# A change to a kernel

A Trainium2 kernel in Tile. Each change is traced through the code before it is run; then its result is given, and at the end why.

## The inputs

From the reference program:

~~~python
D_MODEL = 1024
BATCH = 1
SEQ = 1024
DEPTH = 2
DEC_BATCH = 8
DEC_SEQ = 8
PAST_LEN = 8192
PAGE_SIZE = 128
N_MIXERS = 2
CONV_WIDTH = 3
D_CONV = D_MODEL
N_HEADS = 8
QK_NOPE = 128
QK_ROPE = 64
QK_HEAD = QK_NOPE + QK_ROPE
V_HEAD = 128
KV_LORA = D_MODEL // 4
Q_LORA = 3 * D_MODEL // 8
D_MLA = N_HEADS * V_HEAD
ROPE_THETA = 10000.0
N_MEM = 256
MEM_HEADS = 4
MEM_HEAD_DIM = 128
D_MEM = MEM_HEADS * MEM_HEAD_DIM
D_BRANCH_CONV = D_CONV + D_MEM
D_BRANCH_MLA = D_MLA + D_MEM
CONV_SPLITS = [D_CONV, 2 * D_CONV, 3 * D_CONV, 3 * D_CONV + D_MEM]
MLA_SPLITS = [Q_LORA, Q_LORA + KV_LORA, Q_LORA + KV_LORA + QK_ROPE, Q_LORA + KV_LORA + QK_ROPE + D_MEM]
EPS = 1e-6
SM_SCALE = QK_HEAD ** -0.5
MEM_SCALE = MEM_HEAD_DIM ** -0.5
Q_BLOCK = 128
KV_BLOCK_PAGES_MAX = 16
kernel_name = 'hybrid_shortconv_mla_memory_step'
~~~

## The kernel

This version passes the check below. Parts that the changes do not touch are left out, as marked.

~~~python
import numpy as np
MANUAL = False
import concourse.bass as bass
from concourse import mybir
F = mybir.dt.float32
R = mybir.dt.float32r
I32 = mybir.dt.int32
BF = mybir.dt.bfloat16
PSUM = bass.MemoryType.PSUM
DRAM = bass.MemoryType.DRAM
AF = mybir.ActivationFunctionType
ALU = mybir.AluOpType
# ... lines 13 to 15 left out
NP = 1024
NS = 64
NT = NP + NS
DB = 8
DS = 8
NPG = 64
NPOOL = 640
# ... lines 23 to 29 left out
MLAG = 2
# ... lines 31 to 46 left out
KL = list(range(6, 12)) + list(range(6))
NATB = 4
RECB = 2
# ... lines 50 to 71 left out
        self.p0, self.np, self.sample, self.chunks, self.side = p0, np_, sample, chunks, side
        self.T = np_ + (NS if sample else 0)
        self.tiles = [(128 * i, 128) for i in range(np_ // 128)] + ([(np_, NS)] if sample else [])
# ... lines 75 to 80 left out
def build(nc, tc, I, O):
    A, V, G, T, S = nc.scalar, nc.vector, nc.gpsimd, nc.tensor, nc.sync
    def pool(name, bufs=1, side=None, space=None):
# ... lines 84 to 91 left out
    class Pools:
        def __init__(self, side=None):
            self.open, self.side = [], side
        def new(self, name, bufs=1):
# ... lines 96 to 101 left out
        def close(self, n=None):
            n = len(self.open) if n is None else n
            for _ in range(n):
                self.open.pop().__exit__(None, None, None)
    base = Pools()
    NB = {"v": V, "g": G}[NBE]
# ... lines 108 to 116 left out
    def pst(tag, name):
        return psx.tile([128, 512], F, tag=tag, name=name, bufs=2 if tag == "s" else 1)
    vec = pc.tile([128, NV], F, name="vec")
    S.dma_start(out=vec, in_=I["vec"])
    ident = pc.tile([128, 128], F, name="ident")
    ones = pc.tile([128, 128], F, name="ones")
    G.memset(ones, 1.0)
# ... lines 124 to 130 left out
    def consts():
        S.dma_start(out=ident, in_=I["ident"])
        S.dma_start(out=stc, in_=I["stc"])
        S.dma_start(out=rows, in_=I["rows"][:, 0:RMK].broadcast_to([128, RMK]))
        S.dma_start(out=cmask, in_=I["cmask"])
        G.tensor_copy(idb, ident)
        G.tensor_copy(cmb, cmask)
        G.tensor_tensor(out=gq, in0=vcol(VGQ), in1=vcol(VGK), op=ALU.mult)
# ... lines 139 to 152 left out
    def split(h, l, src, he="a", le="v"):
        if he == "a":
            A.activation(h, src, AF.Copy)
        else:
            V.tensor_copy(h, src)
        sub(V if le == "v" else G, l, src, h)
    def mm3(out, wh, wl, xh, xl, first, last):
        T.matmul(out, wh, xh, start=first, stop=False)
        T.matmul(out, wh, xl, start=False, stop=False)
        T.matmul(out, wl, xh, start=False, stop=last)
    cnt = [0]
    sm = {}
    def rsqrt_(p, out, v, shape):
        cnt[0] += 1
        t = p.tile(shape, F, tag="rsq", name=f"rsq{cnt[0]}")
        P = shape[0]
        t, out, v = t[0:P], out, v
        V.tensor_scalar(out=out.bitcast(I32), in0=v.bitcast(I32), scalar1=-0.5, scalar2=float(0x5F3759DF), op0=ALU.mult, op1=ALU.add)
        for _ in range(3):
# ... lines 172 to 174 left out
    def stat_r(p, sqs, tiles, n, tag, eps=EPS, keep=None):
        nt = len(tiles)
        ps = pst("x", "stat" + tag)
# ... lines 178 to 188 left out
    def bcast_tok(p, r, tiles, Tn, tag):
        out = []
        for b0 in range(0, len(tiles), 4):
            ts = tiles[b0:b0 + 4]
            ps = pst("s" if len(tiles) > 4 else "x", "bc" + tag)
# ... lines 194 to 200 left out
    def split_g(h, l, x, c):
        A.activation(h, x, AF.Copy, scale=vcol(c))
        V.scalar_tensor_tensor(out=l, in0=x, scalar=vcol(c), in1=h.bitcast(F), op0=ALU.mult, op1=ALU.subtract)
# ... lines 204 to 206 left out
    def norm_T(pt, x, gcol, tiles, Tn, xH, xL, tag, le="g", ae=None, load=None):
        acc = pt.tile([128, Tn], F, name="sqa" + tag, tag="sqa")
        A.activation(acc, x[:, 0, :], AF.Square)
        for k in range(1, 8):
# ... lines 211 to 213 left out
            if ae and SQB[k % 2] == "g":
                G.tensor_tensor(out=sq, in0=x[:, k, :], in1=x[:, k, :], op=ALU.mult)
# ... lines 216 to 220 left out
    def norm_T2(pt, xk, acc, gcol, tiles, Tn, xH, xL, tag, le="g"):
# ... lines 222 to 232 left out
    class Stream:
        def __init__(self, pr, ph, srcs, ncol, tag, le="g", he="a", bufs=2, rbufs=None):
            self.pr, self.ph, self.srcs, self.n, self.tag, self.le, self.he, self.bufs = pr, ph, srcs, ncol, tag, le, he, bufs
            self.rbufs = rbufs or bufs
            self.raw, self.hl = {}, {}
            self.nl = self.nsp = 0
        def load_part(self, j, n):
            if j == 0:
                self.raw[0] = self.pr.tile([128, self.n], F, name="wr" + self.tag, tag="wr", bufs=self.rbufs)
                self.nl = 1
            c = slice(j * self.n // n, (j + 1) * self.n // n)
            S.dma_start(out=self.raw[0][:, c], in_=self.srcs[0][:, c])
        def load_to(self, i):
            while self.nl <= min(i, len(self.srcs) - 1):
# ... lines 247 to 250 left out
                self.raw[self.nl] = t
                self.nl += 1
        def parts(self):
# ... lines 254 to 256 left out
            t = self.raw.pop(self.nsp)
# ... lines 258 to 266 left out
        def get(self, i):
            self.hl.pop(i - 1, None)
# ... lines 269 to 279 left out
    def mem_kv(side=None):
        P = Pools(side)
        pp = P.new("mkv")
        x = pp.tile([128, 8, 256], F, name="memx")
        ws = Stream(pp, pp, [I["memw"][l, u] for l in range(2) for u in range(4)], 2048, "m", *M_ENG, rbufs=MRB)
        warm = pp.tile([128, 2], F, name="warm")
        A.activation(warm, ones[:, 0:2], AF.Copy)
        for j in range(4):
            S.dma_start(out=x[:, 2 * j:2 * j + 2, :], in_=I["memT"][:, 2 * j:2 * j + 2, :])
# ... lines 289 to 309 left out
        for l in range(2):
            gk = pp.tile([128, 128], F, name="gk", tag="gk")
            S.dma_start(out=gk, in_=I["rows"][:, RMK + 128 * l:RMK + 128 * (l + 1)].broadcast_to([128, 128]))
# ... lines 313 to 315 left out
            for u in range(4):
                wh, wl = ws.get(4 * l + u)
                pss = [mmt() for _ in range(2)]
# ... lines 319 to 325 left out
                for m, ps in enumerate(pss):
                    if u < 2:
                        V.tensor_copy(kn[m][:, 2 * u:2 * u + 2, :], ps[:, 0:256].rearrange("p (h d) -> p h d", h=2))
                        for h in range(2):
                            sc = pp.tile([128, 128], F, name="kscr", tag="kscr")
                            A.activation(sc, ps[:, h * 128:(h + 1) * 128], AF.Square, accum_out=ssq[:, 4 * m + 2 * u + h:4 * m + 2 * u + h + 1])
                    else:
                        A.activation(vt[m][:, (u - 2) * 256:(u - 1) * 256], ps[:, 0:256], AF.Copy, scale=sm["memn"][1][:, m:m + 1])
# ... lines 334 to 349 left out
                if u == 2:
                    kT = pp.tile([128, 4, 256], F, name="mkT", tag="mkT")
                    for m in range(2):
                        ps = pst("x", "mkt")
                        for h in range(4):
                            T.transpose(ps[:, h * 128:(h + 1) * 128], kn[m][:, h, :], ident)
                        A.activation(kT[:, :, m * 128:(m + 1) * 128], ps.rearrange("p (h t) -> p h t", h=4), AF.Copy, scale=vcol(VMQ + l))
# ... lines 357 to 365 left out
    def mem_part(l, g, pp, ws, qi, xH, xL, ydst, done, pq, rb=None, fill=None):
        nt = g.np // 128
        yd = {}
        if g.sample:
            QZ = pq.tile([128, 8, 160], F, name="mQZ")
            SQ = pq.tile([128, 2, 128], F, name="mSQ")
            G.memset(QZ, 0.0)
            sm["mem"] = QZ, SQ, yd
        def qpart(h, d):
# ... lines 375 to 382 left out
            for c0, n in g.chunks:
# ... lines 384 to 391 left out
                if m < n:
                    A.activation(QZ[:, :, 40 * h:40 * h + 8], ps[:, m:n].rearrange("p (b t) -> p b t", t=8), AF.Copy, scale=vcol(VMQ + l))
# ... lines 394 to 401 left out
            for j, (c0, n) in enumerate(g.chunks):
                ps = mmt()
                fm(ps, n, w, 8, xH, xL, c0)
                if j == 0:
                    st = pst("x", "mst")
# ... lines 407 to 417 left out
        def soft(d):
            d["P"] = []
            for i in range(0, nt, 2):
                ps = mmt("msc")
                for j in range(2):
                    c = slice((i + j) * 128, (i + j + 1) * 128)
                    mm3(ps[:, j * 256:(j + 1) * 256], d["qH"][:, c], d["qL"][:, c], d["kH"][:, 0:256], d["kL"][:, 0:256], True, True)
                yield 0.7
                mx = pp.tile([128, 2], F, name="mmx", tag="mmx", bufs=2)
                nb = pp.tile([128, 2], F, name="mnb", tag="mnb", bufs=2)
                ls = pp.tile([128, 2], F, name="mls", tag="mls", bufs=2)
                V.tensor_reduce(out=mx, in_=ps.rearrange("p (h m) -> p h m", h=2), axis=AX.X, op=ALU.max)
                V.scalar_tensor_tensor(out=nb, in0=mx, scalar=-1.0, in1=d["rs"][:, i:i + 2], op0=ALU.mult, op1=ALU.mult)
                pt = pp.tile([128, 2, 256], F, name="mP", tag="mP", bufs=2)
                for j in range(2):
                    A.activation(pt[:, j, :], ps[:, j * 256:(j + 1) * 256], AF.Exp, bias=nb[:, j:j + 1], scale=d["rs"][:, i + j:i + j + 1], accum_out=ls[:, j:j + 1])
# ... lines 434 to 437 left out
        def pvpart(d):
            h = d["h"]
            H, L = [pp.tile([128, 2, g.np], R, name=f"mPT{x}", tag=f"mPT{x}") for x in "HL"]
            for i in range(0, nt, 2):
                ps = pst("x", "mtr")
# ... lines 443 to 450 left out
            for c0 in range(0, g.np, 384):
                n = min(384, g.np - c0)
                y = mmt("my")
                for kb in range(2):
                    c = slice(256 + kb * 128, 256 + (kb + 1) * 128)
# ... lines 456 to 467 left out
        for _ in range(FILL if fill else 0):
            yield next(fill)
        yield from pvpart(prev)
    def samples(l, g, pp, nb):
        QZ, SQ, yd = sm["mem"]
        kv = []
        def load(n):
            while len(kv) <= min(n, 15):
# ... lines 476 to 478 left out
                S.dma_start(out=t, in_=I["cvm" if isv else "ckm"][l, 4 * gg + b].rearrange("p a f -> p (a f)"))
# ... lines 480 to 482 left out
        for gg in range(2):
            st = pst("x", "sst")
# ... lines 485 to 497 left out
            mx = pp.tile([128, 1], F, name="smx", tag="smx")
            V.tensor_reduce(out=mx, in_=ps[:, 0:256], axis=AX.X, op=ALU.max)
            V.scalar_tensor_tensor(out=mx, in0=mx, scalar=-1.0, in1=r, op0=ALU.mult, op1=ALU.mult)
            pt = pp.tile([128, 256], F, name="smp", tag="smp")
            ls = pp.tile([128, 1], F, name="sml", tag="sml")
            A.activation(pt, ps[:, 0:256], AF.Exp, bias=mx, scale=r, accum_out=ls)
# ... lines 504 to 506 left out
            tp = pst("s", "smt")
# ... lines 508 to 518 left out
            A.activation(yo, ps, AF.Copy)
            yield SY
            tp = pst("s", "smu")
# ... lines 522 to 530 left out
    def silu2(p, out, ps, n, rb=None):
# ... lines 532 to 535 left out
        A.activation(t[:, 0:n], ps[:, 0:n], AF.Tanh, scale=0.5)
        V.scalar_tensor_tensor(out=out, in0=t[:, 0:n], scalar=1.0, in1=ps[:, 0:n], op0=ALU.add, op1=ALU.mult)
    hist = pc.tile([128, 8, 2], F, name="hist")
    G.memset(hist, 0.0)
# ... lines 540 to 551 left out
    def in0(g, xH, xL, ytile, done, pq, last=None):
        P = Pools(g.side)
# ... lines 554 to 556 left out
        ws = Stream(pw, pw, [I["wi0"][u] for u in order], 1024, "i0", *(A_ENG if g.sample else W_ENG))
# ... lines 558 to 565 left out
        def conv(cb, u0, pp):
# ... lines 567 to 569 left out
            G.tensor_copy(vb[:, 0:2], hist[:, cb, :])
            if g.sample:
                vs = vb[:, 2 + g.np:].rearrange("p (b w) -> p b w", w=10)
                G.tensor_copy(vs[:, :, 0:2], stc[:, cb])
            for c0, n, ps in prod(u0):
                yield 0.01 * n
                A.activation(u[:, c0:c0 + n], ps[:, 0:n], AF.Copy)
# ... lines 577 to 584 left out
            if g.sample:
                parts.append((cv[:, g.np:].rearrange("p (b t) -> p b t", t=8), [vs[:, :, j:j + 8] for j in range(3)]))
                G.tensor_copy(newc[:, cb, 2:18].rearrange("p (b w) -> p b w", w=2), vs[:, :, 8:10])
                G.tensor_copy(hist[:, cb, :], vb[:, g.np:g.np + 2])
            else:
                G.tensor_copy(newc[:, cb, 0:2], vb[:, g.np:g.np + 2])
            for o, vv in parts:
                cw = [vcol(VCW + 3 * cb + j) for j in range(3)]
# ... lines 593 to 600 left out
            y = ytile(cb)
# ... lines 602 to 604 left out
            done(cb, y)
        half = 4 if g.sample else HB
        for cb in range(half):
            yield from conv(cb, 4 * cb, pp)
# ... lines 609 to 625 left out
        for cb in range(half, 8):
            if cb == 7 and last:
                last()
            yield from conv(cb, 8 + 4 * cb, pp)
# ... lines 630 to 640 left out
    def out0(g, get, xsrc, acc, keep, px=None, held=None, wpre=()):
        P = Pools(g.side)
# ... lines 643 to 645 left out
        def weights():
            p = P.new("p2w" + str(g.p0))
            ws = Stream(p, p, [I["wo0"][u][:, 768 * j:768 * (j + 1)] for u in range(8) for j in ((1, 0) if px and u == 7 else (0, 1))], 768, "o0", *(A_ENG if g.sample else W_ENG), bufs=2)
            ws.raw.update(enumerate(wpre))
# ... lines 650 to 663 left out
        for oc in range(8):
            xr = pp.tile([128, g.T], F, name="xr", tag="yld" if px else "xr", bufs=RXB if px else 2)
            S.dma_start(out=xr, in_=xsrc[:, oc, :])
            pss = [mmt() for _ in g.chunks]
            ks = KL if held is not None and oc == 7 else list(range(12))
            for j in range(2):
                wh, wl = ws.get(2 * oc + j)
                cp = list(zip(g.chunks, pss))
                kj = ks[6 * j:6 * j + 6]
                for k, ((c0, n), ps) in ([(k, c) for k in kj for c in cp] if oc == 0 or ks is KL else [(k, c) for c in cp for k in kj]):
                    kk = k % 6
                    mm3(ps[:, 0:n], wh[:, kk * 128:(kk + 1) * 128], wl[:, kk * 128:(kk + 1) * 128], yH[YB[k]][:, c0:c0 + n], yL[YB[k]][:, c0:c0 + n], k == ks[0], k == ks[-1])
# ... lines 676 to 697 left out
    def rope(p, out, src, cc, ss, m, nh, tag):
        t1 = p.tile([128, nh, 64], F, name="rp1" + tag, tag="rp1")
        t2 = p.tile([128, nh, 64], F, name="rp2" + tag, tag="rp2")
        cb = cc.rearrange("p (o f) -> p o f", o=1).broadcast_to([m, nh, 64])
        sb = ss.rearrange("p (o f) -> p o f", o=1).broadcast_to([m, nh, 64])
        V.tensor_tensor(out=t1[0:m], in0=src, in1=cb, op=ALU.mult)
        G.tensor_tensor(out=t2[0:m], in0=src, in1=sb, op=ALU.mult)
        V.tensor_tensor(out=out[:, :, 0:32], in0=t1[0:m, :, 0:32], in1=t2[0:m, :, 32:64], op=ALU.subtract)
        V.tensor_tensor(out=out[:, :, 32:64], in0=t2[0:m, :, 0:32], in1=t1[0:m, :, 32:64], op=ALU.add)
    def in1_kv(g, ws, pp, xH, xL, rb):
        wh = pp.tile([128, 8, 320], R, name="wnh")
        wl = pp.tile([128, 8, 320], R, name="wnl")
        def wnat(k):
            for kk in (k, k + 1):
                wr = pp.tile([128, 320], F, name="wnr", tag="wnr", bufs=2)
                S.dma_start(out=wr, in_=I["wi1n"][:, kk, :])
# ... lines 714 to 717 left out
        if g.sample:
            cs9 = pp.tile([128, 2, 64], F, name="cs9")
            S.dma_start(out=cs9[:, 0, :], in_=I["cos"][:, 8, :])
            S.dma_start(out=cs9[:, 1, :], in_=I["sin"][:, 8, :])
        for k in range(3):
# ... lines 723 to 735 left out
            if g.sample:
                G.tensor_copy(cqs[:, k, :], cq[:, g.np:g.T])
        wnat(6)
        V.scalar_tensor_tensor(out=acc, in0=acc1[g], scalar=EPS * 384 / D, in1=acc, op0=ALU.mult, op1=ALU.add)
# ... lines 740 to 747 left out
        V.tensor_scalar(out=ev, in0=xv, scalar1=EPS, scalar2=None, op0=ALU.mult)
        for c0, n, ps in bcast_tok(pp, xr, g.tiles, g.T, "n"):
            A.activation(rb[:, c0:c0 + n], ps[:, 0:n], AF.Copy)
        for i, (c0, m) in enumerate(g.tiles):
# ... lines 752 to 758 left out
            A.activation(scr[0:m], ps[0:m, 0:256], AF.Square, accum_out=s1[0:m])
            A.activation(scr[0:m, 0:64], ps[0:m, 256:320], AF.Square, scale=xr[0:m, i:i + 1], accum_out=sskp[0:m, gi:gi + 1])
# ... lines 761 to 763 left out
            ct = ckvs if m < 128 else pp.tile([128, 256], F, name="ckn", tag="ckn", bufs=2)
            V.scalar_tensor_tensor(out=ct[0:m], in0=ps[0:m, 0:256], scalar=r1[0:m], in1=rows[0:m, RCKV:RCKV + 256], op0=ALU.mult, op1=ALU.mult)
            kg = pp.tile([128, 1, 64], F, name="kg", tag="kg", bufs=2)
            kr = pp.tile([128, 1, 64], F, name="kr", tag="kr", bufs=2)
            V.scalar_tensor_tensor(out=kg[0:m, 0, :], in0=ps[0:m, 256:320], scalar=xr[0:m, i:i + 1], in1=rows[0:m, RKPE:RKPE + 64], op0=ALU.mult, op1=ALU.mult)
            cs = (cosp[:, i, :], sinp[:, i, :]) if m == 128 else (cs9[0:m, 0, :], cs9[0:m, 1, :])
            rope(pp, kr[0:m], kg[0:m], cs[0], cs[1], m, 1, "k")
            if m == 128:
                S.dma_start(out=O["ckv"][gi * 128:(gi + 1) * 128, :], in_=ct)
                S.dma_start(out=O["kpe"][gi * 128:(gi + 1) * 128, :], in_=kr.rearrange("p o f -> p (o f)"))
            else:
                S.dma_start(out=O["ckvs"], in_=ct)
                S.dma_start(out=O["kpes"], in_=kr[0:m].rearrange("p o f -> p (o f)"))
            tp = pst("x", "ckt")
            for cb in range(2):
                T.transpose(tp[:, cb * 128:cb * 128 + m], ct[0:m, cb * 128:(cb + 1) * 128], ident[0:m, 0:m])
            T.transpose(tp[0:64, 256:256 + m], kr[0:m, 0, :], ident[0:m, 0:m])
            src = tp[:, 0:256].rearrange("p (c t) -> p c t", c=2)[:, :, 0:m]
            if m == 128:
                ckT = pp.tile([128, 2, 128], F, name="ckT", tag="ckT", bufs=2)
                kpT = pp.tile([64, 128], F, name="kpT", tag="kpT", bufs=2)
                A.activation(ckT, src, AF.Copy)
                A.activation(kpT, tp[0:64, 256:256 + m], AF.Copy)
                S.dma_start(out=d_ck[:, :, gi * 128:(gi + 1) * 128], in_=ckT)
                S.dma_start(out=d_kp[:, gi * 128:(gi + 1) * 128], in_=kpT)
            else:
                A.activation(ckvsT, src, AF.Copy)
                A.activation(kpesT, tp[0:64, 256:256 + m], AF.Copy)
            yield 3.3
    def in1_mem(g, ws, pp, xH, xL, pq, rb):
        def done(h, y):
            S.dma_start(out=d_ym[h, :, g.p0:g.p0 + g.np], in_=y[:, 0:g.np])
        if g.sample:
            yield from mem_part(1, g, pp, ws, 3, xH, xL, lambda h: pq.tile([128, g.T], F, name=f"ym{h}"), done, pq, rb)
        else:
            yield from mem_part(1, g, pp, ws, 3, xH, xL, lambda h: pp.tile([128, g.T], F, name="ym", tag="ym", bufs=2), done, None, rb)
    def in1_z(g, N, ws, pp, xH, xL, rb):
        for h in range(8):
            if h == PREH and not g.sample:
                mla_load(N.new("pre"))
            w = ws.get(11 + h)
            s2 = pp.tile([128, g.T], F, name="z1", tag="z1", bufs=2)
            for c0, n in g.chunks:
                ps = mmt()
                fm(ps, n, w, 8, xH, xL, c0)
                yield 0.01 * n
                silu2(pp, s2[:, c0:c0 + n], ps, n, rb[:, c0:c0 + n])
            S.dma_start(out=d_s2[h, :, g.p0:g.p0 + g.np], in_=s2[:, 0:g.np])
            if g.sample:
                G.tensor_copy(s2s[:, h, :], s2[:, g.np:g.T])
    def rope_tab(p, i0, n):
        t = p.tile([128, 2, n, 64], F, name="rtab", tag="rtab")
        S.dma_start(out=t[:, 0], in_=I["cos"][:, i0:i0 + n, :])
        S.dma_start(out=t[:, 1], in_=I["sin"][:, i0:i0 + n, :])
        return t[:, 0], t[:, 1]
    def samp_prep():
        RP = Pools("right")
        pk = RP.new("sk")
# ... lines 822 to 829 stand in the diff
        I2 = pk.tile([128, NS], F, name="I2")
        S.dma_start(out=I2, in_=I["i2"])
        PTi = pk.tile([1, DB * NPG], I32, name="PTi")
        sm["ptload"] = S.dma_start(out=PTi, in_=I["pt"]).ins
        IX = pk.tile([128, DB * NPG // 2], I32, name="IX")
        iop = pk.tile([128, 1], F, name="iop")
        S.dma_start(out=iop, in_=I["iop"])
        for s in range(2):
            S.dma_start(out=IX[64 * s:64 * s + 64, :], in_=I["pt2"][s:s + 1, :].broadcast_to([64, 256]))
        V.tensor_scalar(out=IX, in0=IX, scalar1=64.0, scalar2=iop, op0=ALU.mult, op1=ALU.add)
        sm.update(QA=qaf, QPE=QPE, PsT=PsT, m0=m0, l0=l0, I2=I2, PTi=PTi, IX=IX)
        tp_ = Pools("right")
        p = tp_.new("st")
        wk = p.tile([128, 8, 256], F, name="swk")
        S.dma_start(out=wk, in_=I["wuk"].rearrange("h p f -> p h f"))
        kss = p.tile([NS, 8], F, name="kss_")
        scr = p.tile([NS, 512], F, name="kscr_", tag="scr512")
        for q in range(2):
            ps = mmt()
            for cb in range(2):
                T.matmul(ps[0:NS, :], ckvsT[:, cb, :], wk[:, 4 * q:4 * q + 4, cb * 128:(cb + 1) * 128], start=(cb == 0), stop=(cb == 1))
            A.activation(scr, ps[0:NS, :], AF.Square)
            V.tensor_reduce(out=kss[:, 4 * q:4 * q + 4], in_=scr.rearrange("p (h d) -> p h d", h=4), axis=AX.X, op=ALU.add)
        yield 8.0
        kv_ = p.tile([NS, 8], F, name="kv_")
        ks = p.tile([NS, 8], F, name="ks_")
        V.tensor_scalar(out=kv_, in0=kss, scalar1=sskp[0:NS, 8:9], scalar2=1.0 / 192, op0=ALU.add, op1=ALU.mult)
        V.tensor_scalar(out=kv_, in0=kv_, scalar1=EPS, scalar2=None, op0=ALU.add)
        rsqrt_(p, ks, kv_, [NS, 8])
        S.dma_start(out=O["kss"], in_=ks)
        ksx = p.tile([NS, 8, 8], F, name="ksx")
        V.tensor_copy(ksx, ks.rearrange("p (h o) -> p h o", o=1).broadcast_to([NS, 8, 8]))
        tp = pst("s", "ksxT")
        T.transpose(tp[0:NS, 0:NS], ksx.rearrange("p h t -> p (h t)"), ident[0:NS, 0:NS])
        KS = p.tile([NS, NS], F, name="KS")
        V.tensor_copy(KS, tp[0:NS, 0:NS])
        wq = p.tile([128, 3, 1536], F, name="swq")
        S.dma_start(out=wq, in_=I["wuq"])
        qn = p.tile([NS, 8, 192], F, name="qn")
        qf = qn.rearrange("p h d -> p (h d)")
        for c in range(3):
            ps = mmt()
            for k in range(3):
                T.matmul(ps[0:NS, :], cqs[:, k, :], wq[:, k, c * 512:(c + 1) * 512], start=(k == 0), stop=(k == 2))
            V.tensor_copy(qf[:, c * 512:(c + 1) * 512], ps[0:NS, :])
            yield 8.0
        sq = p.tile([NS, 8, 192], F, name="qsq")
        A.activation(sq, qn, AF.Square)
        qs = p.tile([NS, 8], F, name="qs")
        V.tensor_reduce(out=qs, in_=sq, axis=AX.X, op=ALU.add)
        r2 = p.tile([NS, 1], F, name="r2")
        rc = rcq[0:NS, 8:9]
        V.tensor_tensor(out=r2, in0=rc, in1=rc, op=ALU.mult)
        V.tensor_scalar(out=qs, in0=qs, scalar1=r2, scalar2=1.0 / 192, op0=ALU.mult, op1=ALU.mult)
        V.tensor_scalar(out=qs, in0=qs, scalar1=EPS, scalar2=None, op0=ALU.add)
        rq = p.tile([NS, 8], F, name="rq")
        rsqrt_(p, rq, qs, [NS, 8])
        V.tensor_scalar(out=rq, in0=rq, scalar1=rc, scalar2=None, op0=ALU.mult)
        gq_b = p.tile([NS, 192], F, name="gq_b")
        rqk = p.tile([NS, 256], F, name="rqk")
        S.dma_start(out=rqk, in_=I["rows"][:, RQN:RQN + 256].broadcast_to([NS, 256]))
        V.tensor_tensor(out=gq_b[:, 0:128], in0=rqk[:, 0:128], in1=rqk[:, 128:256], op=ALU.mult)
        V.tensor_copy(gq_b[:, 128:192], rows[0:NS, RQPE:RQPE + 64])
        for h in range(8):
            V.scalar_tensor_tensor(out=qn[:, h, :], in0=qn[:, h, :], scalar=rq[:, h:h + 1], in1=gq_b, op0=ALU.mult, op1=ALU.mult)
        qr = p.tile([NS, 8, 64], F, name="qr")
        cosp, sinp = rope_tab(p, 8, 1)
        rope(p, qr, qn[:, :, 128:192], cosp[0:NS, 0, :], sinp[0:NS, 0, :], NS, 8, "s")
        tpn = pst("s", "qnT")
        for h in range(8):
            T.transpose(tpn[:, h * 64:(h + 1) * 64], qn[:, h, 0:128], ident[0:NS, 0:NS])
        qnT = p.tile([128, 8, NS], F, name="qnT")
        A.activation(qnT, tpn.rearrange("p (h t) -> p h t", h=8), AF.Copy)
        tpe = pst("t", "qpT")
        for h in range(8):
            T.transpose(tpe[0:64, h * 64:(h + 1) * 64], qr[:, h, :], ident[0:NS, 0:NS])
        yield 8.0
# ... lines 907 to 914 stand in the diff
            ps = mmt()
            for h in range(8):
                T.matmul(ps[:, h * 64:(h + 1) * 64], wkT[:, h, cb * 128:(cb + 1) * 128], qnT[:, h, :], start=True, stop=True)
            V.tensor_copy(qar[:, cb].rearrange("p b h t -> p h b t"), ps.rearrange("p (h b t) -> p h b t", h=8, b=8))
            yield 8.0
        ps = mmt()
        for b in range(DB):
            o = ps[0:NS, b * 64:(b + 1) * 64]
            for cb in range(2):
                T.matmul(o, qaf[:, cb, b, :], ckvsT[:, cb, :], start=(cb == 0), stop=False)
            T.matmul(o, qpf[:, b, :], kpesT, start=False, stop=True)
        s0 = p.tile([NS, DB, NS], F, name="s0")
        mk = p.tile([NS, DB, NS], F, name="smask")
        S.dma_start(out=mk, in_=I["smask"])
        V.tensor_tensor(out=s0, in0=ps[0:NS, :].rearrange("p (b k) -> p b k", b=DB), in1=KS.rearrange("p (o k) -> p o k", o=1).broadcast_to([NS, DB, NS]), op=ALU.mult)
        V.tensor_tensor(out=s0, in0=s0, in1=mk, op=ALU.add)
        V.tensor_reduce(out=m0[0:64, :], in_=s0, axis=AX.X, op=ALU.max)
        A.activation(m0[64:128, :], m0[0:64, :], AF.Copy)
        V.tensor_tensor(out=s0, in0=s0, in1=m0[0:64, :].rearrange("p (b o) -> p b o", o=1).broadcast_to([NS, DB, NS]), op=ALU.subtract)
        A.activation(s0, s0, AF.Exp, scale=SM)
        V.memset(l0, 0.0)
        V.tensor_reduce(out=l0[0:64, :], in_=s0, axis=AX.X, op=ALU.add)
        tps = pst("s", "psT")
        for b in range(DB):
            T.transpose(tps[0:NS, b * 64:(b + 1) * 64], s0[:, b, :], ident[0:NS, 0:NS])
        A.activation(PsT, tps[0:NS, :].rearrange("p (b k) -> p b k", b=DB), AF.Copy)
        tp_.close()
        yield 8.0
    def samp_attn():
        RP = sm["RP"]
        QA, QPE, PsT, m0, l0, I2, PTi, IX = (sm[k] for k in ("QA", "QPE", "PsT", "m0", "l0", "I2", "PTi", "IX"))
        p = RP.new("sa")
        prec = RP.new("sr")
        NU, UB, CU = 64, 8, 2
        raw, natr, st, acc, regs = {}, {}, {}, {}, {}
        def load_rec(u):
            if u >= NU:
# ... lines 952 to 960 stand in the diff
            natr[u] = []
            for j in range(4):
                if j % 2 == 0:
                    t = p.tile([128, 2, 512], F, name="nat", tag="nat", bufs=NATB)
# ... lines 965 to 987 stand in the diff
        def soft(c):
            b = CU * c // UB
            d = st[c]
            first_c = CU * c % UB == 0
            mold = m0[:, b:b + 1] if first_c else st[c - 1]["mx"]
            lold = l0[:, b:b + 1] if first_c else st[c - 1]["l"]
            nb = p.tile([128, 1], F, name="nb", tag="nb", bufs=2)
            V.tensor_scalar(out=nb, in0=d["mx"], scalar1=-SM, scalar2=None, op0=ALU.mult)
            al = p.tile([128, 1], F, name="al", tag="al", bufs=3)
            A.activation(al, mold, AF.Exp, bias=nb, scale=SM)
            ls = p.tile([128, CU], F, name="ls", tag="ls", bufs=2)
            for i in range(CU):
                A.activation(d["s"][i], d["s"][i], AF.Exp, bias=nb, scale=SM, accum_out=ls[:, i:i + 1])
            lt = p.tile([128, 1], F, name="lt", tag="lt", bufs=2)
            V.tensor_reduce(out=lt, in_=ls, axis=AX.X, op=ALU.add)
            ln = p.tile([128, 1], F, name="ln", tag="ln", bufs=3)
            V.scalar_tensor_tensor(out=ln, in0=lold, scalar=al, in1=lt, op0=ALU.mult, op1=ALU.add)
            d.update(al=al, l=ln)
        def tr(u):
            c, i = u // CU, u % CU
            tp = pst("t", "ptp")
            for j in range(4):
                T.transpose(tp[:, j * 128:(j + 1) * 128], st[c]["s"][i][:, j * 128:(j + 1) * 128], ident)
            return tp
        def trev(u, tp):
            PT = p.tile([128, 4, 2, 64], F, name="PT", tag="PT", bufs=2)
            src = tp.rearrange("p (j a r) -> p j a r", j=4, a=2)
            if PT_ENG[u % len(PT_ENG)] == "a":
                A.activation(PT, src, AF.Copy)
            else:
                V.tensor_copy(PT, src)
            return PT
        def pv(u, PT):
            b, c, i = u // UB, u // CU, u % CU
            d = st[c]
            if u % UB == 0:
                ac = p.tile([128, 256], F, name="acc", tag="acc", bufs=2)
                ps = pst("v", "pv0")
                T.matmul(ps[0:64, 0:256], PsT[:, b, :], ckvs, start=True, stop=True)
                G.memset(ac[64:128, :], 0.0)
                A.activation(ac[0:64, :], ps[0:64, 0:256], AF.Copy)
                acc[b] = ac
            if i == 0:
                d["v"] = pst("v", "pv")
            n = natr.pop(u)
            for j in range(4):
                for ab in range(2):
                    T.matmul(d["v"][64 * ab:64 * ab + 64, 0:256], PT[:, j, ab, :], n[j][:, ab * 256:ab * 256 + 256], start=(i == 0 and j == 0), stop=(i == CU - 1 and j == 3))
        def pvend(u):
            b, c, i = u // UB, u // CU, u % CU
            if i == CU - 1:
                d = st[c]
                V.scalar_tensor_tensor(out=acc[b], in0=acc[b], scalar=d["al"], in1=d["v"][:, 0:256], op0=ALU.mult, op1=ALU.add)
                if u % UB == UB - 1:
                    fin(b, d["l"], d["mx"])
                d["s"] = None
        def fin(b, l, m):
# ... lines 1045 to 1048 left out
            A.activation(sw[0:64], lm[64:128], AF.Copy)
            A.activation(sw[64:128], lm[0:64], AF.Copy)
# ... lines 1051 to 1054 left out
            A.activation(w[:, 0:1], m, AF.Exp, bias=mm, scale=SM)
            A.activation(w[:, 1:2], sw[:, 1:2], AF.Exp, bias=mm, scale=SM)
# ... lines 1057 to 1061 left out
            ps = pst("t", "ol")
            for cb in range(2):
                T.matmul(ps[:, cb * 64:(cb + 1) * 64], acc[b][:, cb * 128:(cb + 1) * 128], dd, start=True, stop=True)
            A.activation(olT[:, :, :, b * 8:(b + 1) * 8], ps[:, 0:128].rearrange("p (c h t) -> p c h t", c=2, h=8), AF.Copy)
            del acc[b]
        LAG = CU
        regs["last"] = sm["ptload"]
# ... lines 1069 to 1094 left out
        S.dma_start(out=cq, in_=d_cq)
        sm["pre"] = cq, rope_tab(p, 0, 8)
    def mla_pre():
        P = Pools("right")
# ... lines 1099 to 1101 left out
        pk = P.new("mk_")
        cqH = pk.tile([128, 3, NP], R, name="cqH")
        cqL = pk.tile([128, 3, NP], R, name="cqL")
        ckH = pk.tile([128, 2, NP], R, name="ckH")
        ckL = pk.tile([128, 2, NP], R, name="ckL")
        ssq = pk.tile([128, 16, 8], F, name="ssq")
        fac = pk.tile([128, 16], F, name="fac")
        V.tensor_copy(ssq[:, 0:8, :], sskp[:, 0:8].rearrange("p (i o) -> p i o", o=1).broadcast_to([128, 8, 8]))
        V.memset(fac[:, 0:8], 1.0 / 192)
        V.scalar_tensor_tensor(out=fac[:, 8:16], in0=rcq[:, 0:8], scalar=1.0 / 192, in1=rcq[:, 0:8], op0=ALU.mult, op1=ALU.mult)
        pw = P.new("mw_")
        wq = Stream(pw, pw, [I["wuqn"][h] for h in range(8)], 384, "q", bufs=1)
        pw2 = P.new("mw2_")
        wk = Stream(pw2, pw2, [I["wuk"][h] for h in range(8)], 256, "k", bufs=1)
        pw3 = P.new("mw3_")
        wv = Stream(pw3, pw3, [I["wuv"][h] for h in range(4)], 512, "v", bufs=1)
# ... lines 1118 to 1131 left out
        S.dma_start(out=wr, in_=I["wuqp"])
        raw = load(d_ck[:, 0, :])
# ... lines 1134 to 1139 left out
        for i in range(8):
# ... lines 1141 to 1146 left out
            V.tensor_reduce(out=ssq[:, 8 + i, :], in_=sq, axis=AX.X, op=ALU.add)
# ... lines 1148 to 1151 left out
            tp = pst("s", "qpt")
# ... lines 1153 to 1155 left out
            A.activation(qt, tp.rearrange("p (h t) -> p h t", h=4), AF.Copy)
            S.dma_start(out=d_qp[:, :, i * 128:(i + 1) * 128].rearrange("h p t -> p h t"), in_=qt)
            if i in CKI[0:2]:
                k = CKI.index(i)
                split(ckH[:, k, :], ckL[:, k, :], raw, "a", "g")
                raw = load(d_ck[:, 1, :]) if k == 0 else load(d_kp, 64)
            if i == CKI[2]:
                for q in (slice(0, 64), slice(64, 128)):
                    A.activation(kpH[q], raw[0:64], AF.Copy)
                sub(V, kpL[0:64], raw[0:64], kpH[0:64])
                A.activation(kpL[64:128], kpL[0:64].bitcast(F), AF.Copy)
# ... lines 1167 to 1170 left out
    def mla():
# ... lines 1172 to 1177 left out
        def psplit(le, h, l, ps, scale=1.0):
            if le == "g":
                t = p.tile([128, 512], F, name="araw", tag="araw", bufs=3)
                A.activation(t, ps, AF.Copy, scale=scale)
                G.tensor_copy(h, t)
                sub(G, l, t, h)
            else:
                A.activation(h, ps, AF.Copy, scale=scale)
                if isinstance(scale, float):
                    sub(V, l, ps, h)
                else:
                    V.scalar_tensor_tensor(out=l, in0=ps, scalar=scale, in1=h.bitcast(F), op0=ALU.mult, op1=ALU.subtract)
        def prep(h):
# ... lines 1191 to 1201 left out
            for c in range(2):
# ... lines 1203 to 1210 left out
                q = slice(c * 512, (c + 1) * 512)
                A.activation(qp[0:64, q], qr[0:64, q], AF.Copy)
                sub(G, qp[64:128, q], qr[0:64, q], qp[0:64, q])
# ... lines 1214 to 1223 left out
            st = pst("v", "ast")
# ... lines 1225 to 1229 left out
            st = pst("v", "ast2")
# ... lines 1231 to 1240 left out
            tk = pst("v", "tk")
# ... lines 1242 to 1268 left out
        def soft(h, i):
            d = hd[h]
            kv = (i + 1) * 128
            ss = p2[0].tile([128, NP], F, name="ass", tag="ass", bufs=MLAG + 2)
            mx = None
            for c0 in range(0, kv, 512):
# ... lines 1275 to 1277 left out
                q = slice(i * 128, (i + 1) * 128)
                k = slice(c0, c0 + n)
# ... lines 1280 to 1287 left out
                V.tensor_tensor_reduce(out=ss[:, c0:c0 + n], in0=o, in1=d["kb"][:, c0:c0 + n], scale=1.0, scalar=-3.0e38 if mx is None else mx, op0=ALU.mult, op1=ALU.max, accum_out=mn)
                mx = mn
            nb = p.tile([128, 1], F, name="anb", tag="anb", bufs=2)
            V.scalar_tensor_tensor(out=nb, in0=mx, scalar=-1.0, in1=d["rq"][:, i:i + 1], op0=ALU.mult, op1=ALU.mult)
            ls = p.tile([128, 1], F, name="als", tag="als", bufs=3)
            A.activation(ss[:, 0:kv], ss[:, 0:kv], AF.Exp, bias=nb, scale=d["rq"][:, i:i + 1], accum_out=ls)
            V.reciprocal(out=ls, in_=ls)
            return ss, ls
        def scale(i, ss, ls):
            kv = (i + 1) * 128
            if SCL[i] == "a":
                A.activation(ss[:, 0:kv], ss[:, 0:kv], AF.Copy, scale=ls)
            else:
                V.tensor_scalar(out=ss[:, 0:kv], in0=ss[:, 0:kv], scalar1=ls, scalar2=None, op0=ALU.mult)
        PTs = {}
        def tr(i, ss):
            out = []
            for b0 in range(0, i + 1, 4):
                nb = min(4, i + 1 - b0)
                ps = pst("s", "atp")
                for b in range(nb):
                    T.transpose(ps[:, b * 128:(b + 1) * 128], ss[:, (b0 + b) * 128:(b0 + b + 1) * 128], ident)
# ... lines 1310 to 1322 left out
        def pvl(h, i, H, L):
            d = hd[h]
            vH, vL = d["v"]
            o = pst("t", "aO")
            hc = slice((h % 2) * 128, (h % 2) * 128 + 128)
# ... lines 1328 to 1331 left out
            def end():
                V.scalar_tensor_tensor(out=d["s2"], in0=d["s2"], scalar=0.5, in1=o[:, 0:256], op0=ALU.mult, op1=ALU.mult)
                (G if (h, i) == (7, 7) else S).dma_start(out=d_ys[h, :, t0:t0 + 256], in_=d["s2"])
# ... lines 1335 to 1338 left out
        for _ in range(5):
# ... lines 1340 to 1344 left out
        for _ in g0:
            next(vg, None)
        for _ in vg:
            pass
        pend, pvq = [], []
        def flush():
            if pvq:
                return pvl(*pvq.pop())
        def step(h, i, ss):
            t = tr(i, ss)
            flush()
            trs(h, i, t)
        for h in range(8):
# ... lines 1358 to 1362 left out
            for i in range(8):
# ... lines 1364 to 1369 left out
                ss, ls = soft(h, i)
                pend.append((h, i, ss))
                if SLAG == 0:
                    scale(i, ss, ls)
# ... lines 1374 to 1377 left out
                if len(pend) > MLAG:
                    step(*pend.pop(0))
                if SLAG == 1:
                    scale(i, ss, ls)
                yield
            for _ in nxt:
# ... lines 1384 to 1393 left out
    def samp_y():
        RP = sm["RP"]
        p = RP.new("sy")
        wv = p.tile([128, 4, 512], F, name="swv")
        S.dma_start(out=wv, in_=I["wuv"].rearrange("h p f -> p h f"))
        ps = pst("t", "sy")
        for h in range(8):
            for cb in range(2):
                c = cb * 256 + (h % 2) * 128
                T.matmul(ps[:, h * 64:(h + 1) * 64], wv[:, h // 2, c:c + 128], olT[:, cb, h, :], start=(cb == 0), stop=(cb == 1))
# ... lines 1404 to 1409 left out
    def load_y(t, b):
        if b < 8:
            S.dma_start(out=t, in_=d_ys[b])
        else:
            S.dma_start(out=t[:, 0:NP], in_=d_ym[b - 8])
            G.tensor_copy(t[:, NP:NT], yms[:, b - 8, :])
# ... lines 1416 to 1419 left out
    def out1_pre():
        PR = Pools("right")
        py = PR.new("o1y")
        pw = PR.new("o1w")
        ws = Stream(pw, pw, [I["wo1"][u] for u in range(8)], 1536, "o1", *O_ENG, rbufs=1)
# ... lines 1425 to 1439 left out
        yield [mmt() for _ in CH], yt, ws, PR, r, py.tile([128, 256], F, name="o1s2")
# ... lines 1441 to 1443 left out
    def out1():
        pss, yt, ws, PR, pre, end = sm["o1"]
        P = Pools()
# ... lines 1447 to 1453 left out
        def get(b):
            if b == KS[len(YPRE)]:
                return pre
            return load_y(yld.pop() if yld else ph.tile([128, NT], F, name="yld1", tag="yld1", bufs=YLB), b)
# ... lines 1458 to 1462 left out
        for oc in range(8):
# ... lines 1464 to 1467 left out
            else:
                pss = [mmt() for _ in CH]
# ... lines 1470 to 1493 left out
        py = L.new("pya")
# ... lines 1495 to 1507 left out
    def group_b(g, xin):
# ... lines 1509 to 1522 left out
        py = L.new("pyb")
# ... lines 1524 to 1536 left out
        def last():
            rx.append(RX.new("rx"))
            for j in range(2):
                wpre.append(rxt())
                S.dma_start(out=wpre[j], in_=I["wo0"][0][:, 768 * j:768 * (j + 1)])
# ... lines 1542 to 1544 left out
        yield from in0(g, xH, xL, lambda b: pre[7] if b == 7 else py.tile([128, g.T], F, name="yr", tag="yr", bufs=2), done, None, last)
# ... lines 1546 to 1564 left out
    def layer1(g, N, xH, xL, pq, start=None):
# ... lines 1566 to 1569 left out
        ws = Stream(pw, pw, [I["wi1"][u] for u in range(19)], 1024, "i1", *(A_ENG if g.sample else W_ENG))
# ... lines 1571 to 1597 left out
    def run(*gens):
        for g in gens:
            for _ in g:
# ... lines 1601 to 1634 left out
    fr = chain(group_a(GA, I["xA"]), ["P"], samp_prep(), ["S"], samp_attn(), samp_y(), ["Y", "pre"], mla_pre(), ["X"])
    fl = chain(mem_kv(), group_b(GB, I["xB"]), mla(), out1())
    interleave(fl, fr, RAT)
    S.dma_start(out=O["newc"], in_=newc)
    cpx.__exit__(None, None, None)
    cpm.__exit__(None, None, None)
    base.close()
    cdram.__exit__(None, None, None)
def _tables():
    inv = np.float32(1.0) / (10000.0 ** (np.arange(0, 64, 2) / 64)).astype(np.float32)
    pos = np.concatenate([np.arange(NP), np.tile(8192 + np.arange(DS), DB), np.zeros(64)]).astype(np.float32)
    ang = (pos[:, None] * inv[None, :]).astype(np.float32)
    c, s = np.cos(ang.astype(np.float64)).astype(np.float32), np.sin(ang.astype(np.float64)).astype(np.float32)
    lay = lambda a: np.ascontiguousarray(np.concatenate([a, a], 1).reshape(9, 128, 64).transpose(1, 0, 2))
    return lay(c), lay(s)
def prepare(inp):
    i = {k: np.asarray(v) for k, v in inp.items()}
    C = np.ascontiguousarray
    fmaj = lambda x: C(x.reshape(-1, 8, 128).transpose(2, 1, 0))
    def units(w, cols):
        k = w.shape[0] // 128
        return C(np.stack([w[:, c:c + 128].reshape(k, 128, 128).transpose(1, 0, 2).reshape(128, k * 128) for c in cols]))
    a = {}
    xp, xs = i["x_prompt"].reshape(NP, D), i["x_sample"].reshape(NS, D)
    a["xA"] = fmaj(np.concatenate([xp[:PA], xs]))
    a["xB"] = fmaj(xp[PA:])
    a["memT"] = fmaj(i["mem_prompt"].reshape(256, D))
    cols = []
    for cb in range(8):
        if cb == 4:
            for h in range(4):
                cols += [3072 + h * 128, 3584 + 1024 + h * 128]
        cols += [cb * 128, 2048 + cb * 128, 3584 + cb * 128, 1024 + cb * 128]
    a["wi0"] = units(i["conv_w_in"], cols)
    a["wo0"] = units(i["conv_w_out"].reshape(12, 128, 1024)[YB].reshape(1536, 1024), range(0, 1024, 128))
    w1 = i["mla_w_in"]
    a["wi1"] = units(w1, [0, 128, 256] + [c + h * 128 for h in range(4) for c in (704, 1216 + 1024)] + [1216 + h * 128 for h in range(8)])
    a["wi1n"] = C(w1[:, 384:704].reshape(8, 128, 320).transpose(1, 0, 2))
    wq = i["mla_w_uq"].reshape(3, 128, 8, 192)
    a["wuqn"] = C(wq[..., :128].transpose(2, 1, 0, 3).reshape(8, 128, 384))
    a["wuqp"] = C(wq[..., 128:].transpose(1, 0, 2, 3).reshape(128, 3, 512))
    a["wuq"] = C(i["mla_w_uq"].reshape(3, 128, 1536).transpose(1, 0, 2))
    wk = i["mla_w_uk"].reshape(2, 128, 8, 128)
    a["wuk"] = C(wk.transpose(2, 1, 0, 3).reshape(8, 128, 256))
    a["wukT"] = C(i["mla_w_uk"].transpose(2, 1, 0))
    a["wuv"] = C(i["mla_w_uv"].reshape(2, 128, 4, 256).transpose(2, 1, 0, 3).reshape(4, 128, 512))
    a["wo1"] = units(i["mla_w_out"], range(0, 1024, 128))
    a["memw"] = C(i["mem_w_kv"].reshape(2, 8, 128, 4, 256).transpose(0, 3, 2, 1, 4).reshape(2, 4, 128, 2048))
    a["ckm"] = C(i["cache_mem_k"].transpose(0, 1, 4, 3, 2))
    a["cvm"] = C(i["cache_mem_v"].reshape(2, 8, 2, 128, 512).transpose(0, 1, 3, 2, 4))
    a["stc"] = C(i["state_conv"].reshape(8, 2, 8, 128).transpose(3, 2, 0, 1))
    vec = np.empty((128, NV), np.float32)
    col = lambda v: v.reshape(-1, 128).T
    vec[:, VG0:VG0 + 8] = col(i["conv_norm_g"])
    vec[:, VG1:VG1 + 8] = col(i["mla_norm_g"])
    vec[:, VGM:VGM + 16] = col(i["mem_norm_g"])
    vec[:, VGQL:VGQL + 3] = col(i["mla_q_lora_g"])
    vec[:, VGQ] = i["mla_q_g"][:128]
    vec[:, VGK] = i["mla_k_g"][:128]
    vec[:, VMQ:VMQ + 2] = i["mem_q_g"].T
    vec[:, VCW:VCW + 24] = i["conv_w"].reshape(3, 8, 128).transpose(2, 1, 0).reshape(128, 24)
    a["vec"] = vec
    a["rows"] = C(np.concatenate([i["mla_ckv_g"], i["mla_q_g"][128:], i["mla_k_g"][128:], i["mem_k_g"].reshape(-1), i["mla_q_g"][:128], i["mla_k_g"][:128]])[None])
    pt = i["page_table"].reshape(1, DB * NPG)
# ... lines 1699 to 1712 stand in the diff
    a["i2"] = C(np.concatenate([np.eye(64), np.eye(64)]).astype(np.float32))
    a["iop"] = (np.arange(128) % 64).astype(np.float32)[:, None].copy()
    q = np.arange(128)
    a["cmask"] = np.where(q[:, None] >= q[None, :], 0.0, NEG).astype(np.float32)
    r = np.arange(64)
    ok = (np.arange(8)[None, :, None] == r[None, None, :] // 8) & (r[:, None, None] % 8 >= r[None, None, :] % 8)
    a["smask"] = np.where(ok, 0.0, NEG).astype(np.float32)
    a["cos"], a["sin"] = _tables()
    return a
OUTS = dict(yT=(128, 8, NT), newc=(128, 8, 18), ckv=(NP, 256), kpe=(NP, 64), ksT=(8, NP), ckvs=(NS, 256), kpes=(NS, 64), kss=(NS, 8), mk=(2, 256, 512), mv=(2, 256, 512))
def finish(r):
    C = np.ascontiguousarray
    y = r["yT"].transpose(2, 1, 0).reshape(NT, D)
    nc_ = r["newc"]
    cp = nc_[:, :, 0:2].transpose(2, 1, 0).reshape(1, 2, D)
    cs = nc_[:, :, 2:18].reshape(128, 8, 8, 2).transpose(2, 3, 1, 0).reshape(8, 2, D)
    return (C(y[:NP])[None], C(y[NP:]).reshape(DB, DS, D), C(cp), C(cs),
            r["ckv"][None], r["kpe"][None], C(r["ksT"].T)[None],
            r["ckvs"].reshape(DB, DS, 256), r["kpes"].reshape(DB, DS, 64), r["kss"].reshape(DB, DS, 8),
            r["mk"].reshape(2, 1, 256, 4, 128), r["mv"].reshape(2, 1, 256, 4, 128))
def kernel(**inputs):
    import concourse.bacc as _bacc
    import concourse.tile as _tile
    from concourse.bass_utils import run_bass_kernel_spmd as _run
    arrays = prepare(inputs)
    nc = _bacc.Bacc("TRN2", target_bir_lowering=False, num_devices=1)
    I = {k: nc.dram_tensor(k, v.shape, mybir.dt.from_np(v.dtype), kind="ExternalInput").ap() for k, v in arrays.items()}
    O = {k: nc.dram_tensor("out_" + k, s, F, kind="ExternalOutput").ap() for k, s in OUTS.items()}
    with _tile.TileContext(nc) as tc:
        build(nc, tc, I, O)
    r = _run(nc, [arrays], core_ids=[0]).results[0]
    return finish({k: np.asarray(r["out_" + k]).reshape(s) for k, s in OUTS.items()})
~~~

## The check

Each version is built for the chip and then run in the instruction-level simulator with its race detector on. The run must end, and the outputs must be finite and agree with the reference within bounds. A version can fail by a data race, a semaphore race, a deadlock, NaN or inf, wrong values, a read of memory that it has not written, or a refusal by the build. The simulator fills memory that was never written with NaN and refuses most reads of bytes that still belong to an earlier tile. Tile gives a tile its slot at its first write; tiles of one tag take their slots in the order in which the code first writes them, while other ready work may be reordered; a deadlock over slots is found when the kernel is built.

## Change 1, to the kernel above

~~~diff
--- before.py
+++ after.py
@@ -822,8 +822,7 @@
         sm["RP"], sm["pk"] = RP, pk
         qar = pk.tile([128, 2, DB, 8, 8], F, name="qar")
         qaf = qar.rearrange("p c b h t -> p c b (h t)")
-        QPE = pk.tile([128, DB, 2, 64], F, name="QPE")
-        G.memset(QPE, 0.0)
+        QPE = pk.tile([128, DB, 64], F, name="QPE")
         PsT = pk.tile([NS, DB, NS], F, name="PsT")
         m0 = pk.tile([128, DB], F, name="m0")
         l0 = pk.tile([128, DB], F, name="l0")
@@ -907,8 +906,8 @@
         qpr = p.tile([64, DB, 8, 8], F, name="qpr")
         V.tensor_copy(qpr.rearrange("p b h t -> p h b t"), tpe[0:64, :].rearrange("p (h b t) -> p h b t", h=8, b=8))
         qpf = qpr.rearrange("p b h t -> p b (h t)")
-        V.tensor_copy(QPE[0:64, :, 0, :], qpf)
-        A.activation(QPE[64:128, :, 1, :], qpf, AF.Copy)
+        V.tensor_copy(QPE[0:64], qpf)
+        A.activation(QPE[64:128], qpf, AF.Copy)
         wkT = p.tile([128, 8, 256], F, name="wkT")
         S.dma_start(out=wkT, in_=I["wukT"])
         for cb in range(2):
@@ -952,9 +951,10 @@
                 return
             with tc.issue_after(regs["last"]):
                 v = nc.values_load_multi_w_load_instructions(PTi[0:1, 8 * u:8 * u + 8], engines=[ET.SP], min_val=0, max_val=NPOOL - 1)[1]
-            t = raw[u] = prec.tile([128, 8, 384], F, name="rec", tag="rec", bufs=RECB)
+            t = raw[u] = prec.tile([128, 8 * 384 + 64], F, name="rec", tag="rec", bufs=RECB)
             for i in range(8):
-                regs["last"] = S.dma_start(out=t[:, i, :], in_=I["rec"][bass.ds(v[i], 1), :, :].rearrange("o p f -> (o p) f")).ins
+                k = 64 * (i // 4)
+                regs["last"] = S.dma_start(out=t[:, 384 * i + k:384 * i + k + 384], in_=I["rec"][bass.ds(v[i], 1), :, k:k + 384].rearrange("o p f -> (o p) f")).ins
         def load_nat(u):
             if u >= NU:
                 return
@@ -965,23 +965,31 @@
                     natr[u] += [t[:, 0, :], t[:, 1, :]]
                 q = 4 * u + j
                 G.indirect_dma_start(out=t[:, j % 2, :], out_offset=None, in_=I["nat"], in_offset=bass.IndirectOffsetOnAxis(ap=IX[:, q:q + 1], axis=0), bounds_check=NPOOL * 64 - 1)
+        def part(t, o):
+            return t[:, 64:].rearrange("p (i f) -> p i f", i=8)[:, :, o:o + 64]
         def scores(u):
             b = u // UB
-            s = pst("s", "sAB")
+            s = [pst("s", "sAB") for _ in range(2)]
             t = raw[u]
-            for cb, ab in ((cb, ab) for cb in range(3) for ab in range(2)):
-                o = s[64 * ab:64 * ab + 64, :]
-                if cb < 2:
-                    T.matmul(o, QA[:, cb, b, :], t[:, :, cb * 128 + ab * 64:cb * 128 + ab * 64 + 64], start=(cb == 0), stop=False)
-                else:
-                    T.matmul(o, QPE[:, b, ab, :], t[:, :, 256:320], start=False, stop=True)
+            for x in range(2):
+                for cb in range(2):
+                    for ab in range(2):
+                        T.matmul(s[x][64 * ab:64 * ab + 64, 0:256], QA[:, cb, b, :], part(t, cb * 128 + ab * 64)[:, 4 * x:4 * x + 4, :], start=(cb == 0), stop=False)
+            kp = t[:, 0:1536].rearrange("p (i f) -> p i f", i=4)[:, :, 0:64], part(t, 320)[:, 4:8, :]
+            for x in range(2):
+                for ab in range(2):
+                    q = slice(64 * (ab ^ x), 64 * (ab ^ x) + 64)
+                    T.matmul(s[x][64 * ab:64 * ab + 64, 0:256], QPE[q, b, :], kp[x][q], start=False, stop=True)
             return s
         def combine(u, s):
             b, c = u // UB, u // CU
             ss = p.tile([128, 512], F, name="ss", tag="ss", bufs=2 * CU)
-            mx = p.tile([128, 1], F, name="mx", tag="mx", bufs=4)
             init = st[c]["mx"] if u % CU else (m0[:, b:b + 1] if u % UB == 0 else st[c - 1]["mx"])
-            V.tensor_tensor_reduce(out=ss.rearrange("p (g k) -> p g k", g=8), in0=s.rearrange("p (g k) -> p g k", g=8), in1=raw.pop(u)[:, :, 320:384], scale=1.0, scalar=init, op0=ALU.mult, op1=ALU.max, accum_out=mx)
+            sc = part(raw.pop(u), 256)
+            for x in range(2):
+                mx = p.tile([128, 1], F, name="mx", tag="mx", bufs=6)
+                V.tensor_tensor_reduce(out=ss[:, 256 * x:256 * x + 256].rearrange("p (g k) -> p g k", g=4), in0=s[x][:, 0:256].rearrange("p (g k) -> p g k", g=4), in1=sc[:, 4 * x:4 * x + 4, :], scale=1.0, scalar=init, op0=ALU.mult, op1=ALU.max, accum_out=mx)
+                init = mx
             d = st.setdefault(c, {"s": []})
             d["mx"] = mx
             d["s"].append(ss)
@@ -1699,14 +1707,16 @@
     a["pt"] = C(pt)
     a["pt2"] = C(pt.reshape(256, 2).T)
     ckv = i["cache_ckv"]
-    rec = np.empty((NPOOL, 128, 384), np.float32)
+    rec = np.empty((NPOOL, 128, 448), np.float32)
+    kpe = i["cache_kpe"].transpose(0, 2, 1)
+    ks = i["cache_kscale"].transpose(0, 2, 1)
     for cb in range(2):
-        rec[:, :, cb * 128:(cb + 1) * 128] = ckv[:, :, cb * 128:(cb + 1) * 128].transpose(0, 2, 1)
-    rec[:, 0:64, 256:320] = i["cache_kpe"][:, 0:64].transpose(0, 2, 1)
-    rec[:, 64:128, 256:320] = i["cache_kpe"][:, 64:128].transpose(0, 2, 1)
-    ks = i["cache_kscale"].transpose(0, 2, 1)
+        rec[:, :, 64 + cb * 128:192 + cb * 128] = ckv[:, :, cb * 128:(cb + 1) * 128].transpose(0, 2, 1)
     for ab in range(2):
-        rec[:, 64 * ab:64 * ab + 64, 320:384] = np.repeat(ks[:, :, 64 * ab:64 * ab + 64], 8, axis=1)
+        h = slice(64 * ab, 64 * ab + 64)
+        rec[:, h, 0:64] = kpe[:, :, h]
+        rec[:, h, 320:384] = np.repeat(ks[:, :, h], 8, axis=1)
+        rec[:, h, 384:448] = kpe[:, :, 64 - 64 * ab:128 - 64 * ab]
     a["rec"] = rec
     a["nat"] = C(ckv.reshape(NPOOL, 2, 64, 256).transpose(0, 2, 1, 3).reshape(NPOOL * 64, 512))
     a["ident"] = np.eye(128, dtype=np.float32)
~~~

### Trace

1. The hunks in order.
- `samp_prep`: `QPE` goes from [128, 8, 2, 64] to [128, 8, 64]; `G.memset(QPE, 0.0)` is removed.
- The two `QPE` copies now fill partitions 0:64 and 64:128 from `qpf`.
- `load_rec`: tag "rec" becomes [128, 3136]; page i lands at column 384i+k from source columns k:k+384, k = 64·(i//4).
- New view `part`; `scores` takes two PSUM tiles of tag "s"; the position matmuls contract over 64 partitions; `combine` runs two reduces; tag "mx" goes from 4 to 6 slots.
- `prepare`: `rec` becomes 448 columns wide.

2. Is `QPE` fully written without the memset? `V.tensor_copy(QPE[0:64], qpf)` and `A.activation(QPE[64:128], qpf, AF.Copy)` each write [64, 8, 64], the shape of `qpf`. Together they cover all 128 partitions. Both halves hold the same query, rows d, columns (h t). The memset carried a write-after-write edge to these two copies. `QA=qaf` and `QPE` reach `samp_attn` through `sm` under unchanged names.

3. Host layout of a page, partition half h = ab. Columns 0:64 hold `kpe[:, :, h]`, so half 0 has tokens 0:64 and half 1 has tokens 64:128. Columns 64:320 hold the two transposed ckv blocks. Columns 320:384 hold the key scales, half ab for tokens of half ab. Columns 384:448 hold `kpe[:, :, 64 - 64 * ab:128 - 64 * ab]`: ab=0 gives tokens 64:128, ab=1 gives tokens 0:64, the swapped order. All 448 columns of `np.empty` are assigned.

4. The loads. i=0: destination 0:384, source 0:384. i=3: 1152:1536, source 0:384. i=4: k=64, destination 1600:1984, source 64:448. i=7: 2752:3136, the end of the tile. Columns 1536:1600 are never written. Whether anything reads them is the question for step 5. Pages 0 to 3 carry straight kpe, ckv and scale; pages 4 to 7 carry ckv, scale and swapped kpe.

5. `part(t, o)` addresses column 64+384i+o, 64 wide; `t[:, 64:]` is 3072 = 8·384 columns. For i<4, tile column 384i+s holds source column s, so `part` gives source 64+o. For i≥4, tile column 384i+64+j holds source 64+j, so again source 64+o.
- ckv: o = 0, 64, 128, 192 gives source 64..320, block cb, token half ab. Largest column for i=3: 1216+192+64 = 1472.
- scales: o=256 gives source 320:384; for i=3, columns 1472:1536, ending just before the hole.
- `part(t, 320)` for i=3 would be 1536:1600, the hole, but the slice `[:, 4:8, :]` keeps i=4 (1920:1984) to i=7 (3072:3136), source 384:448.
- `kp[0]` reads `t[:, 0:1536]` at 384i..384i+64, source 0:64.
No instruction operand covers 1536:1600.

6. Position matmuls, with `q` at 64·(ab ^ x).
- x=0, ab=0: rows 0:64, straight kpe, tokens 0:64.
- x=0, ab=1: rows 64:128, straight, tokens 64:128.
- x=1, ab=0: rows 64:128, swapped half 1, tokens 0:64.
- x=1, ab=1: rows 0:64, swapped half 0, tokens 64:128.
Each matches the token half ab of its ckv matmuls. Both operands start at the same partition, 0 or 64, and the output starts at 0 or 64, as the Trainium skill, "TensorE: Matmul & The Clock Gate", requires of tile positions. The moving operand is 4·64 = 256 columns. In `ss`, column 256x+64g+k is page 4x+g, token k, the old page order, so `tr` and `pv` see the same layout. `sc[:, 4 * x:4 * x + 4, :]` scales the same pages. The arithmetic agrees with the old version.

7. Accumulation bits. Each `s[x]` has its own bank. Per bank, ab=0 writes quadrants 0 and 1 and ab=1 writes quadrants 2 and 3; each starts once with `start=(cb == 0)`. A start clears only the quadrants it writes, so the groups leave each other alone. Three matmuls add per group, the last with `stop=True`. Columns 256:512 stay unwritten, and `combine` reads `s[x][:, 0:256]` only.

8. Are two row tiles writing one bank at once? The order on TensorE after the eight 128-row matmuls:
- M1: rows 0:64, output columns tile 0, bank s0.
- M2: rows 64:128, tile 64, bank s0.
- M3: rows 64:128, tile 0, bank s1.
- M4: rows 0:64, tile 64, bank s1.
M1 and M2 target one PSUM tile from different row tiles. M3 and M4 do the same. The old code never did this: its zero-padded `QPE[:, b, ab, :]` kept all 128 rows. The Trainium skill, "TensorE: Matmul & The Clock Gate", states that matmuls start and end in program order but that those on distinct row groups overlap, a few nanoseconds apart. Between two TensorE instructions Tile gives queue order only, and no line puts a semaphore between M1 and M2. They are in flight together on every trip, from u=0.

9. Does the quadrant split close it? M1 writes s0 partitions 0:64, M2 writes s0 partitions 64:128: different quadrants. The Trainium skill, "PSUM — Partial Sum Buffer", quotes the vendor: different column tiles may share a bank on disjoint partitions, but different row tiles may not access the same bank at the same time, and software must synchronise them. The measured error there is for one bank and quadrant, so the measurement does not cover this pair, but the rule is stated per bank. The XOR does not satisfy it: it spreads each row tile over both banks, so each bank receives both row tiles. One bank per row tile would have needed bank s0 written from rows 0:64 alone, and M2 breaks that. The step from M2 to M3 keeps rows 64:128 and changes bank, which is safe. The suspicion stands for the pairs M1/M2 and M3/M4.

10. Slots of tag "s", `bufs=2`. `scores(u)` now holds both slots until `combine(u)` reads them. If the driver issued `scores(u+1)` before `combine(u)`, the TensorE writes would wait on reduces that depend on `scores(u)`, `raw[u]`, earlier maxima and free slots of tags "ss" and "mx". The driver loop, lines 1069 to 1094, is left out. The printed users (`tr` with "atp") take at most two tiles and their readers are left out. The printed lines show no cycle.

11. Tag "mx". Two tiles per u, four per chunk. `soft(c)` reads `st[c - 1]["mx"]` (tile 4c−1) and `d["mx"]` (tile 4c+3). With six slots, tile 4c+5 can take a free slot while 4c−1 is still held. The old four slots likewise left one for 2c+3, the last tile of chunk c+1, while 2c−1 was held. `soft(c)` needs nothing from chunk c+1; whether it is issued on VectorE early enough lies in the omitted loop. The chain `init = mx` passes the running maximum through both halves; at u%2=1 `st[c]["mx"]` is the x=1 value.

12. Space. "rec" grows 256 bytes per slot, 512 in all; `QPE` shrinks from 4096 to 2048 bytes. SBUF use falls. No PSUM tag is added.

13. Weighing. Layout, values, written bytes and accumulation bits close in steps 2 to 7. A slot deadlock (steps 10, 11) is possible but rests on unprinted lines. The fault the printed lines show on every trip is step 9: two row tiles writing one PSUM bank with only queue order between them. Should the check judge by bank and quadrant, the version would pass; a refusal at build is also possible. The forecast is a PSUM bank conflict at the first `scores(0)`, between M1 and M2.

Verdict before the run: it fails with a data race (chance of passing: 40 in 100).

### Result

The version passed the check. It also gave the right result on a Trainium2 chip.

## Why change 1 passed

A near version failed with a data race:

~~~text
PsumBankConflict: PSUM bank conflict (core 0): PE WRITE(sAB_7242) and the earlier PE WRITE(sAB_7242) both use PSUM bank 5, partitions 0-31, and nothing orders them: the earlier instruction is PE instruction #3975 and engine PE is only synchronized with PE instructions through #3896. PSUM collision: two Tensor Engine matmuls from different row tiles (stationary operands at SBUF partitions 0 and 64, tiling mode 64x64) write the same PSUM bank quadrant (partitions 0-63 and 0-63) without ordering. The PE array runs different row tiles of one tiling mode concurrently; on trn2 this is NRT error 1004 (PSUM_COLLISION) at 4 or more fp32 columns per matmul and silently wrong sums at 1-2 columns.
[cut]
~~~

From that version to this one:

~~~diff
--- before.py
+++ after.py
@@ -970,19 +970,25 @@
         def scores(u):
             b = u // UB
-            s = pst("s", "sAB")
+            s = [pst("s", "sAB") for _ in range(2)]
             t = raw[u]
-            for cb, ab in ((cb, ab) for cb in range(2) for ab in range(2)):
-                T.matmul(s[64 * ab:64 * ab + 64, :], QA[:, cb, b, :], part(t, cb * 128 + ab * 64), start=(cb == 0), stop=False)
+            for x in range(2):
+                for cb in range(2):
+                    for ab in range(2):
+                        T.matmul(s[x][64 * ab:64 * ab + 64, 0:256], QA[:, cb, b, :], part(t, cb * 128 + ab * 64)[:, 4 * x:4 * x + 4, :], start=(cb == 0), stop=False)
             kp = t[:, 0:1536].rearrange("p (i f) -> p i f", i=4)[:, :, 0:64], part(t, 320)[:, 4:8, :]
-            for x, ab in ((x, ab) for x in range(2) for ab in range(2)):
-                q = slice(64 * (ab ^ x), 64 * (ab ^ x) + 64)
-                T.matmul(s[64 * ab:64 * ab + 64, 256 * x:256 * x + 256], QPE[q, b, :], kp[x][q], start=False, stop=(x == 1))
+            for x in range(2):
+                for ab in range(2):
+                    q = slice(64 * (ab ^ x), 64 * (ab ^ x) + 64)
+                    T.matmul(s[x][64 * ab:64 * ab + 64, 0:256], QPE[q, b, :], kp[x][q], start=False, stop=True)
             return s
         def combine(u, s):
             b, c = u // UB, u // CU
             ss = p.tile([128, 512], F, name="ss", tag="ss", bufs=2 * CU)
-            mx = p.tile([128, 1], F, name="mx", tag="mx", bufs=4)
             init = st[c]["mx"] if u % CU else (m0[:, b:b + 1] if u % UB == 0 else st[c - 1]["mx"])
-            V.tensor_tensor_reduce(out=ss.rearrange("p (g k) -> p g k", g=8), in0=s.rearrange("p (g k) -> p g k", g=8), in1=part(raw.pop(u), 256), scale=1.0, scalar=init, op0=ALU.mult, op1=ALU.max, accum_out=mx)
+            sc = part(raw.pop(u), 256)
+            for x in range(2):
+                mx = p.tile([128, 1], F, name="mx", tag="mx", bufs=6)
+                V.tensor_tensor_reduce(out=ss[:, 256 * x:256 * x + 256].rearrange("p (g k) -> p g k", g=4), in0=s[x][:, 0:256].rearrange("p (g k) -> p g k", g=4), in1=sc[:, 4 * x:4 * x + 4, :], scale=1.0, scalar=init, op0=ALU.mult, op1=ALU.max, accum_out=mx)
+                init = mx
             d = st.setdefault(c, {"s": []})
             d["mx"] = mx
~~~

The riskiest place is the four position matmuls in `scores`, which now contract over 64 partitions from row tile 0 or 64 with only queue order between them. The deciding rule, in the message and in the measurement on the skill page that step 9 cites: TensorE writes from different row tiles of one tiling mode collide when they share a bank and a quadrant without ordering.

`s = [pst("s", "sAB") for _ in range(2)]` gives each x its own bank. In `s[x][64 * ab:64 * ab + 64, 0:256]` with `q` at `64 * (ab ^ x)`, `s[0]` takes partitions 0:64 from row tile 0 and 64:128 from row tile 64; `s[1]` takes the reverse. Among these four matmuls, every quadrant of every bank meets one row tile.

The near version had one tile, `s[64 * ab:64 * ab + 64, 256 * x:256 * x + 256]`. For ab=0, x=0 came from rows 0:64 and x=1 from rows 64:128, both into partitions 0:64, in disjoint columns. That is the pair in the message, since no other two 64-row matmuls of one `scores` call write partitions 0-63: `sAB_7242` twice, bank 5, stationary operands at partitions 0 and 64.

The vendor's sentence in the same skill page forbids different row tiles one bank outright; the message judges by quadrant. The two differ. The correct chip result sides with the quadrant for this case.

The trace in hindsight. Step 9 went wrong: "the measurement does not cover this pair, but the rule is stated per bank", then "The suspicion stands for the pairs M1/M2 and M3/M4." It assumed that the vendor's per-bank sentence is the tested rule. The same page defines a collision and measures the row-tile error per bank and quadrant, and quotes the hardware team that two engines may access different quadrants of one bank together. Step 9 had already found M1 on partitions 0:64 and M2 on 64:128, and step 8's list shows no quadrant of a bank written by two row tiles. "The XOR does not satisfy it" is true of the vendor's per-bank rule, which the check did not apply. The near version had `ab ^ x` too; one bank per x is what keeps two row tiles off one quadrant. Step 13 named this reading and ranked it second, and wrongly called step 9's pairs a fault that the printed lines show on every trip.

Step 12's sizes are per partition and recount correctly at 256 bytes per slot. The slot deadlock raised in steps 10 and 11 did not occur. Step 10 also listed too few printed users of tag "s": `samp_prep` takes it for "ksxT", "qnT" and "psT", and their readers are printed.

To carry over. When a change makes matmuls contract over 64 partitions from different row tiles, list row tile, PSUM tile and output partitions for each one. Two row tiles of one tiling mode on one bank and quadrant, with nothing ordering them, collide even in disjoint columns, while this kernel's pairs on different quadrants of one bank passed and ran correctly on the chip.
